# A change to a kernel

A Trainium2 kernel in raw Bass. Each change is traced through the code before it is run; then its result is given, and at the end why.

## The inputs

From the reference program:

~~~python
D_MODEL = 1024
BATCH = 1
SEQ = 256
DEPTH = 2
BLOCK = 128
MLA_HEADS = 8
MLA_NOPE = 64
MLA_ROPE = 32
MLA_V = 64
MLA_Q_RANK = 256
MLA_KV_RANK = 128
ROPE_BASE = 10000.0
CONV_CH = 256
CONV_GROUPS = 4
CONV_WIDTH = 31
SWA_HEADS = 4
SWA_KV_HEADS = 2
SWA_HEAD_DIM = 64
WINDOW = 128
MLA_OUT = MLA_HEADS * MLA_V
SWA_OUT = SWA_HEADS * SWA_HEAD_DIM
D_MIX = MLA_OUT + CONV_CH + SWA_OUT
IN_SPLITS = (MLA_Q_RANK, MLA_KV_RANK, MLA_ROPE, 2 * CONV_CH,
             SWA_HEADS * SWA_HEAD_DIM, SWA_KV_HEADS * SWA_HEAD_DIM, SWA_KV_HEADS * SWA_HEAD_DIM)
D_IN = 256 + 128 + 32 + 512 + 256 + 128 + 128
N_SUBKEYS = 128
N_EXPERTS = N_SUBKEYS * N_SUBKEYS
PEER_HEADS = 8
PEER_QDIM = 256
PEER_TOPK = 16
DN_ALPHA = (2 * DEPTH) ** 0.25
DN_BETA = (8 * DEPTH) ** -0.25
EPS = 1e-6
ADA_SCALE = 0.1
kernel_name = "hybrid_mla_conformer_swa_peer_deepnorm"
_drawn_inputs = setup_inputs
def setup_inputs(seed: int = 0) -> dict:
    key = jax.random.key(seed)
    ks = jax.random.split(key, 32)
    f32 = jnp.float32
    L, D = DEPTH, D_MODEL
    def nrm(k, shape, scale):
        return jax.random.normal(k, shape, f32) * scale
    def gain(k, shape):
        return 1.0 + 0.02 * jax.random.normal(k, shape, f32)
    return {
        "x": nrm(ks[0], (BATCH, SEQ, D), 1.0),
        "c": nrm(ks[1], (BATCH, D), 1.0),
        "w_ada": nrm(ks[2], (L, D, 6 * D), ADA_SCALE * D ** -0.5),
        "b_ada": nrm(ks[3], (L, 6 * D), 0.02),
        "w_in": nrm(ks[4], (L, D, D_IN), D ** -0.5),
        "g_q": gain(ks[5], (L, MLA_Q_RANK)),
        "w_uq": nrm(ks[6], (L, MLA_Q_RANK, MLA_HEADS * (MLA_NOPE + MLA_ROPE)), MLA_Q_RANK ** -0.5),
        "g_kv": gain(ks[7], (L, MLA_KV_RANK)),
        "w_ukv": nrm(ks[8], (L, MLA_KV_RANK, MLA_HEADS * (MLA_NOPE + MLA_V)), MLA_KV_RANK ** -0.5),
        "w_dw": nrm(ks[9], (L, CONV_WIDTH, CONV_CH), CONV_WIDTH ** -0.5),
        "b_dw": nrm(ks[10], (L, CONV_CH), 0.02),
        "g_conv": gain(ks[11], (L, CONV_CH)),
        "b_conv": nrm(ks[12], (L, CONV_CH), 0.02),
        "w_pw": nrm(ks[13], (L, CONV_CH, CONV_CH), CONV_CH ** -0.5),
        "b_pw": nrm(ks[14], (L, CONV_CH), 0.02),
        "sinks": nrm(ks[15], (L, SWA_HEADS), 1.0),
        "w_o": nrm(ks[16], (L, D_MIX, D), DN_BETA * D_MIX ** -0.5),
        "g_ln1": gain(ks[17], (L, D)),
        "b_ln1": nrm(ks[18], (L, D), 0.02),
        "w_pq": nrm(ks[19], (L, D, PEER_HEADS * PEER_QDIM), D ** -0.5),
        "sub_keys": nrm(ks[20], (L, PEER_HEADS, 2, N_SUBKEYS, PEER_QDIM // 2), (PEER_QDIM // 2) ** -0.5),
        "u_tab": nrm(ks[21], (L, N_EXPERTS, D), D ** -0.5),
        "v_tab": nrm(ks[22], (L, N_EXPERTS, D), DN_BETA),
        "g_ln2": gain(ks[23], (L, D)),
        "b_ln2": nrm(ks[24], (L, D), 0.02),
    }
def setup_inputs(seed=0):
    import zlib
    import numpy as np
    out = dict(_drawn_inputs(seed))
    spreads = {}
    factors = {'g_q': 4.278, 'g_kv': 3.329, 'g_conv': 2.699, 'b_conv': 3.123, 'sinks': 5.752}
    for name, (base, spread) in spreads.items():
        noise = np.random.default_rng([zlib.crc32(name.encode()), seed]).standard_normal(out[name].shape)
        drawn = base * np.exp(spread * noise) if base else spread * noise
        out[name] = __import__('jax').numpy.asarray(drawn.astype(out[name].dtype))
    for name, factor in factors.items():
        out[name] = (out[name] * factor).astype(out[name].dtype)
    return out
~~~

## The kernel

This version passes the check below. Parts that the changes do not touch are left out, as marked.

~~~python
import concourse.bass as bass
from concourse import mybir
from concourse.alu_op_type import AluOpType as ALU
from contextlib import ExitStack
F32 = mybir.dt.float32
U32 = mybir.dt.uint32
ACT = mybir.ActivationFunctionType
AX = mybir.AxisListType
P = 128
LAYERS = 2
D = 1024
SEQ = 256
TB = SEQ // P
KC = D // P
Q_RANK, KV_RANK, ROPE, CONV, TAPS = 256, 128, 32, 256, 31
MH, NOPE, MV = 8, 64, 64
QK = NOPE + ROPE
SH, SKV, SD = 4, 2, 64
AH = MH + SH
O_CQ, O_CKV, O_KR, O_CONV = 0, 256, 384, 416
O_QS, O_KS, O_VS = 928, 1184, 1312
D_IN = 1440
PROJ_N = D_IN // 3
CC = CONV // P
PAD = TAPS - 1
PH, PK, TOPK, NSUB = 8, 128, 16, 128
NEXP = NSUB * NSUB
GROUPS = PH * TB
ADA_N = 6 * D // GROUPS
ALPHA = float((2 * LAYERS) ** 0.25)
EPS = 1e-6
MLA_SCALE = float(QK) ** -0.5
SWA_SCALE = float(SD) ** -0.5
LOWEST = -3.0e38
MASKED = -1.0e30
SH1, SC1, GT1, SH2, SC2, GT2 = range(6)
RECTS = [(0, 1, 16), (1, 1, 8), (2, 2, 5), (4, 4, 3), (8, 8, 1)]
NCAND = sum(na * nb for _, na, nb in RECTS)
C_ID = 0
C_FULL = C_ID + P
C_BAND = C_FULL + 2 * P
C_COS = C_BAND + 2 * P
C_SIN = C_COS + TB * ROPE // 2
C_IOTA = C_SIN + TB * ROPE // 2
C_ONES = C_IOTA + NCAND
C_HALF = C_ONES + P
C_END = C_HALF + 2
UR = 4
VR = 4
SPAN = 4
PICKS = GROUPS * TOPK
U_TURN = PICKS + UR
V_TURN = PICKS + VR
DVE_STEPS = 35
PICK_PARTS = 8
SMALL_LOADS = 10
ADA_C = ADA_N // P
ADA_FIRST = 6
COLS_B = 6 * KC
GT1_ROW, SC2_ROW, SH2_ROW, GT2_ROW = range(4)
TICK = [None]
def hold(eng, sem, value):
    eng.wait_ge(sem, value)
    if not isinstance(value, int):
        eng.sem_inc(TICK[0], 1)
class Chain:
    def __init__(self, eng, sem):
        self.eng, self.sem, self.base, self.n = eng, sem, 0, 0
    def __call__(self, ins):
        ins.then_inc(self.sem, 1)
        self.n += 1
    def sync(self):
        hold(self.eng, self.sem, self.base + self.n)
def retrieval_loop(eng, body, chain=None, steps=0):
    spans = GROUPS // SPAN
    start = chain.base + chain.n if chain else 0
    with eng.Fori(0, spans - 1) as it:
        for j in range(SPAN):
            if chain:
                chain.base, chain.n = it * (SPAN * steps) + (start + j * steps), 0
            body(it, it * SPAN + j, j, False)
            if chain:
                assert chain.n == steps, chain.n
    if chain:
        chain.base, chain.n = start + (spans - 1) * SPAN * steps, 0
    for j in range(SPAN):
        body(spans - 1, (spans - 1) * SPAN + j, j, True)
def build(nc, x, c, w_ada, b_ada, w_in, g_q, w_uq, g_kv, w_ukv, w_dw, b_dw, g_conv, b_conv, w_pw,
          b_pw, sinks, w_o, g_ln1, b_ln1, w_pq, sub_keys, u_tab, v_tab, g_ln2, b_ln2, consts, out):
    ctx = ExitStack()
    with ctx:
        def sb(name, shape, dt=F32):
            return ctx.enter_context(nc.sbuf_tensor(name, shape, dt))
        cst = sb("cst", [P, C_END])
        win = sb("win", [P, KC * D_IN])
        ring = sb("ring", [P, UR + VR, D])
# ... lines 97 to 99 left out
        modc = sb("modc", [P, LAYERS, COLS_B])
# ... lines 101 to 107 left out
        ccol = sb("ccol", [P, KC])
# ... lines 109 to 129 left out
        eidf = sb("eidf", [P, TOPK])
        best = sb("best", [P, TB, TOPK])
        nbest = sb("nbest", [P, TB])
        warm = sb("warm", [P, TB])
        uidx = sb("uidx", [P, TB, TOPK], U32)
        vidx = sb("vidx", [P, TB, TOPK], U32)
        gexp = sb("gexp", [P, TB, TOPK])
        gsum = sb("gsum", [P, TB])
        ginv = sb("ginv", [P, TB])
        dots = sb("dots", [P, TB, TOPK])
        gel = sb("gel", [P, TB, TOPK])
        coef = sb("coef", [P, TB, TOPK])
        diag = sb("diag", [P, VR, P])
        ident = cst[:, C_ID:C_ID + P]
        full_mask = cst[:, C_FULL:C_FULL + 2 * P]
        band_mask = cst[:, C_BAND:C_BAND + 2 * P]
# ... lines 146 to 148 left out
        zero_row = cst[0:1, C_FULL:C_FULL + P]
        any_row = cst[0:1, 0:512]
        iota_row = cst[:, C_IOTA:C_IOTA + NCAND]
        def view(t, lo, *shape):
            n = 1
            for d in shape:
                n *= d
            ap = t[:, lo:lo + n]
            if len(shape) == 2:
                return ap.rearrange("p (a b) -> p a b", a=shape[0])
            if len(shape) == 3:
                return ap.rearrange("p (a b c) -> p a b c", a=shape[0], b=shape[1])
            return ap
        def rows(ap, parts, shape):
            return ap[0:parts].rearrange("p (a b) -> p a b", a=shape)
        def over(ap, n):
            return ap.unsqueeze(1).to_broadcast([P, n, ap.shape[1]])
        def each(ap, n):
            return ap.unsqueeze(2).to_broadcast([P, ap.shape[1], n])
        win_w = view(win, 0, KC, D_IN)
        wo_w = view(wo, 0, KC, D)
        lnr = lnr3[:, 0:2, :]
        ada_w = [view(wo, t * KC * ADA_N, KC, ADA_N) for t in range(2)]
# ... lines 172 to 187 left out
        S = view(win, 5632, AH, 2 * P)
# ... lines 189 to 197 left out
        eq = view(junk, 0, TOPK // 2, NCAND)
        pb = [ctx.enter_context(nc.psum_tensor(f"pb{i}", [P, 512], F32)) for i in range(8)]
        Y = [(pb[0], pb[1]), (pb[2], pb[3])]
        Q_BANK, QS_BANK, ADA_BANK = pb[4], pb[5], (pb[6], pb[7])
        def mcol(l, part, k):
            return modc[:, l, part * KC + k:part * KC + k + 1]
        sum_batches = [(range(ADA_FIRST), pb[6]), (range(6, 12), pb[2]), (range(12, 13), pb[7]), (range(13, 16), pb[0])]
        sums_behind_projection = {1: (6,), 2: (7,), 3: (8,), 4: (9,), 5: (10, 11)}
        sums_behind_qkv, sums_behind_scores = (12,), (13, 14, 15)
        POOL_CHUNKS, POOL_BATCH = 6, 4
        IN_SPAN = POOL_CHUNKS + 1
        def in_span(j):
            left, groups = GROUPS - IN_SPAN, SPAN - 1
            return range(IN_SPAN + left * j // groups, IN_SPAN + left * (j + 1) // groups) if j < groups else range(0)
        def ada_tile(i):
            lo = KC * ADA_N
            return (view(win, 0, KC, ADA_N), view(win, lo, KC, ADA_N), view(win, 2 * lo, KC, ADA_N),
                    view(rr, 0, KC, ADA_N), view(rr, lo, KC, ADA_N))[i] if i < 5 else ada_w[i % 2]
        def pool_tile(i):
            tiles = (view(lnr3[:, :, :].rearrange("p a n -> p (a n)"), 0, KC, ADA_N), ada_w[0], ada_w[1])
            return tiles[(0, 0, 0, 1, 2, 0)[i]]
        def pool_place(i):
            if i < POOL_BATCH:
                return mods[:, :, :].rearrange("p a n -> p (a n)")[:, i * ADA_N:(i + 1) * ADA_N]
            return view(rr, 6976 + (i - POOL_BATCH) * ADA_N, ADA_N)
        def terms_place(i):
            if i == 14:
                return view(rr, 6976 + 2 * ADA_N, ADA_N)
            return h[:, i % 2, (i // 2 % 2) * 512:(i // 2 % 2) * 512 + ADA_N]
# ... lines 227 to 230 left out
        conv_col_made conv_act conv_pw_made conv_pw_out sc_made mask_out max_ready exp_out pT_made
        pT_out o_made o_out oT_made oT_out mix_made ln1_done h2_ready h2T_made h2T_out sk_made sk_out
        gained var_ready root_out q_made q_out qT_made qT_out s_made s_out wpq_in0 wpq_in1 idx_ready picks_ready
        gate_out u_used gelu_out coef_ready vidx_ready diag_ready v_used y_made ln2_done
        out_stored""".split()
        s = {n: ctx.enter_context(nc.semaphore(n)) for n in names}
        TICK[0] = s["tick"]
        first_in = [ctx.enter_context(nc.semaphore(f"first_in{i}")) for i in range(ADA_FIRST)]
        u_in = [ctx.enter_context(nc.semaphore(f"u_in{i}")) for i in range(UR)]
        v_in = [ctx.enter_context(nc.semaphore(f"v_in{i}")) for i in range(VR)]
# ... lines 241 to 244 left out
        def _(sp):
            sp.dma_start(cst[:, :], consts).then_inc(s["consts_in"], 16)
            sp.dma_start(ccol[:, :], c.rearrange("b (k p) -> p (b k)", p=P), allow_slow_non_contiguous=True).then_inc(s["c_in"], 16)
            def load_small(l):
                got = s["small_in"]
                sp.dma_start(wuq, w_uq[l].rearrange("(k p) n -> p k n", p=P)).then_inc(got, 16)
                sp.dma_start(wukv, w_ukv[l]).then_inc(got, 16)
                sp.dma_start(wpw, w_pw[l].rearrange("(k p) n -> p k n", p=P)).then_inc(got, 16)
                sp.dma_start(cols[:, 0:2], g_q[l].rearrange("(k p) -> p k", p=P), allow_slow_non_contiguous=True).then_inc(got, 16)
                sp.dma_start(cols[:, 2:3], g_kv[l].rearrange("(k p) -> p k", p=P), allow_slow_non_contiguous=True).then_inc(got, 16)
                for j, w in enumerate((b_dw, g_conv, b_conv, b_pw)):
                    sp.dma_start(cols[:, 3 + 2 * j:5 + 2 * j], w[l].rearrange("(k p) -> p k", p=P),
                                 allow_slow_non_contiguous=True).then_inc(got, 16)
                sp.dma_start(sinkb[:, :], sinks[l:l + 1, :].to_broadcast([P, SH])).then_inc(got, 16)
            def wpq_load(l, hd):
                src = w_pq[l].rearrange("(k p) n -> p k n", p=P)[:, :, hd * 2 * PK:(hd + 1) * 2 * PK]
                sp.dma_start(wpq_w[hd % 2], src).then_inc(s[f"wpq_in{hd % 2}"], 16)
            def ln_load(l, gain, offset):
                for j, w in enumerate((gain, offset)):
                    sp.dma_start(lnr[:, j, :], w[l:l + 1, :].to_broadcast([P, D])).then_inc(s["ln_in"], 16)
# ... lines 265 to 269 left out
            def chunk_load(i):
                got = first_in[i] if i < ADA_FIRST else s[f"ada_in{i % 2}"]
                sp.dma_start(ada_tile(i), w_ada[0].rearrange("(k p) n -> p k n", p=P)[:, :, i * ADA_N:(i + 1) * ADA_N]
                             ).then_inc(got, 16)
            def next_load(i, to, got):
                sp.dma_start(to, w_ada[1].rearrange("(k p) n -> p k n", p=P)[:, :, i * ADA_N:(i + 1) * ADA_N]
                             ).then_inc(got, 16)
            def pool_load(i):
                next_load(i, pool_tile(i), s[f"pool_in{i % 3}"])
# ... lines 279 to 352 left out
        def _(pool):
            asked = gained = 0
            def reciprocal_roots(lo, n, times):
                nonlocal asked
                for _ in range(times):
                    asked += 1
                    pool.wait_ge(s["var_ready"], asked)
                    nc.gpsimd.tensor_tensor(stat[:, lo:lo + n], stat[:, lo:lo + n],
                                            cst[:, C_HALF:C_HALF + n], ALU.pow).then_inc(s["root_out"], 1)
# ... lines 362 to 375 left out
            def gain_and_offset(t, done):
                nonlocal gained
                nc.gpsimd.tensor_tensor(xs[:, t, :], xs[:, t, :], lnr[:, 0, :], ALU.mult).then_inc(s["gained"], 1)
                gained += 1
                pool.wait_ge(s["gained"], gained)
                nc.gpsimd.tensor_tensor(xs[:, t, :], xs[:, t, :], lnr[:, 1, :], ALU.add).then_inc(done, 1)
            for l in range(LAYERS):
# ... lines 383 to 397 left out
                def gather_u(i, t, k):
                    hold(pool, s["u_used"], i * TOPK + (U_TURN * l + k + 1))
                    nc.gpsimd.indirect_dma_start(
                        out=ring[:, k % UR, :], out_offset=None, in_=u_flat,
                        in_offset=bass.IndirectOffsetOnAxis(ap=uidx[:, t, k:k + 1], axis=0)
                    ).then_inc(u_in[k % UR], 16)
                def gather_v(i, t, k):
                    hold(pool, s["v_used"], i * TOPK + (V_TURN * l + k + 1))
                    nc.gpsimd.indirect_dma_start(
                        out=ring[:, UR + k % VR, :], out_offset=None, in_=v_flat,
                        in_offset=bass.IndirectOffsetOnAxis(ap=vidx[:, t, k:k + 1], axis=0)
                    ).then_inc(v_in[k % VR], 16)
                def body(it, i, j, last):
                    more = not (last and j == SPAN - 1)
                    if more:
                        hold(pool, s["idx_ready"], i + (GROUPS * l + 2))
                    hold(pool, s["vidx_ready"], i + (GROUPS * l + 1))
                    for k in range(TOPK):
                        if more:
                            gather_u(i + 1, (j + 1) % TB, k)
                        gather_v(i, j % TB, k)
                pool.wait_ge(s["idx_ready"], GROUPS * l + 1)
                for k in range(TOPK):
                    gather_u(0, 0, k)
# ... lines 422 to 429 left out
        def _(act):
            copy = nc.scalar.copy
            f = nc.scalar.activation
            def sums_out(n):
                chunks, bank = sum_batches[n]
                act.wait_ge(s["ada_made"], chunks[-1] + 1)
                lo, m = chunks[0] * ADA_C, len(chunks) * ADA_C
                copy(modc[:, 0, lo:lo + m], bank[:, 0:m]).then_inc(s["ada_out"], len(chunks))
            def pool_sums_out(n, bank):
                lo, hi = ((0, POOL_BATCH), (POOL_BATCH, POOL_CHUNKS))[n]
                act.wait_ge(s["pool_made"], n + 1)
                copy(modc[:, 1, lo * ADA_C:hi * ADA_C], bank[:, 0:(hi - lo) * ADA_C]).then_inc(s["pool_out"], 1)
            def late_out(i):
                act.wait_ge(s["late_made"], i - POOL_CHUNKS + 1)
                copy(modc[:, 1, i * ADA_C:(i + 1) * ADA_C], ADA_BANK[i % 2][:, 0:ADA_C]).then_inc(s["late_out"], 1)
            def rows_out(l, part, banks):
                act.wait_ge(s["rep_made"], 4 * l + part + 1)
                for n in range(2):
                    e = copy(mods[:, part, n * 512:(n + 1) * 512], banks[n][:, :])
                e.then_inc(s["rep_out"], 1)
            act.wait_ge(s["c_in"], 16)
            f(ccol[:, :], ccol[:, :], ACT.Silu).then_inc(s["cs_ready"], 1)
            act.wait_ge(s["cols_made"], 1)
            nb, nl = LAYERS * COLS_B, 4 * LAYERS * KC
            copy(colT[:, 0:nb], pb[0][:, 0:nb])
            copy(colT[:, nb:nb + nl], pb[1][:, 0:nl]).then_inc(s["cols_out"], 1)
            sums_out(0)
            for l in range(LAYERS):
# ... lines 458 to 554 left out
                for b in range(4):
                    act.wait_ge(s["sk_made"], 4 * l + b + 1)
                    copy(skT[:, 4 * b:4 * b + 4, :], rows(pb[4 + b], P, 4)).then_inc(s["sk_out"], 1)
                def query_out(g):
                    hold(act, s["q_made"], g + (GROUPS * l + 1))
                    copy(qrow[:, :], Q_BANK[:, 0:2 * PK]).then_inc(s["q_out"], 1)
                    hold(act, s["qT_made"], g + (GROUPS * l + 1))
                    copy(qT2[:, :, :], rows(QS_BANK[:, 0:2 * P], P, 2)).then_inc(s["qT_out"], 1)
                def scores_out(g, t):
                    hold(act, s["s_made"], g + (GROUPS * l + 1))
                    copy(sc[:, t, :, :], rows(QS_BANK[:, 2 * P:4 * P], P, 2)).then_inc(s["s_out"], 1)
                def gate_exp(g, t):
                    hold(act, s["picks_ready"], g + (GROUPS * l + 1))
                    f(gexp[:, t, :], best[:, t, :], ACT.Exp, bias=nbest[:, t:t + 1],
                      accum_out=gsum[:, t:t + 1]).then_inc(s["gate_out"], 1)
                    f(warm[:, t:t + 1], cst[:, C_HALF:C_HALF + 1], ACT.Gelu)
                def gelu(g, t):
                    hold(act, s["u_used"], g * TOPK + (U_TURN * l + UR + TOPK))
                    f(gel[:, t, :], dots[:, t, :], ACT.Gelu).then_inc(s["gelu_out"], 1)
                def diagonals(i, t, ks):
                    for k in ks:
                        hold(act, s["v_used"], i * TOPK + (V_TURN * l + k + 1))
                        f(diag[:, k % VR, :], ident, ACT.Copy, scale=coef[:, t, k:k + 1]
                          ).then_inc(s["diag_ready"], 1)
                def body(it, i, j, last):
                    t = j % TB
                    hold(act, s["coef_ready"], i + (GROUPS * l + 1))
                    asks = not (last and j + 3 >= SPAN)
                    diagonals(i, t, range(12))
                    if asks:
                        query_out(i + 3)
                    diagonals(i, t, (12,))
                    if asks:
                        hold(act, s["idx_ready"], i + (GROUPS * l + 2))
                        scores_out(i + 3, (j + 3) % TB)
                    diagonals(i, t, (13,))
                    if not (last and j + 2 >= SPAN):
                        gate_exp(i + 2, t)
                    diagonals(i, t, (14, 15))
                    if last and l == 0:
                        for n in in_span(j):
                            late_out(n)
                    if not (last and j + 1 >= SPAN):
                        gelu(i + 1, (j + 1) % TB)
                for g in range(3):
# ... lines 600 to 609 left out
                    if g == 2:
                        act.wait_ge(s["idx_ready"], GROUPS * l + 1)
                    scores_out(g, t)
                rows_out(l, GT2_ROW, ADA_BANK)
                gate_exp(0, 0)
                gate_exp(1, 1)
                gelu(0, 0)
# ... lines 617 to 621 left out
        def _(dve):
# ... lines 623 to 641 left out
            def gain_and_offset(to, t, gain, offset, done):
                chain(v.tensor_tensor(to[:, t, :], xs[:, t, :], gain, ALU.mult))
                chain.sync()
                v.tensor_tensor(to[:, t, :], to[:, t, :], offset, ALU.add).then_inc(done, 1)
            def add_offsets(l, lo, hi):
                chain(v.tensor_tensor(modc[:, l, lo:hi], modc[:, l, lo:hi],
                                      colT[:, l * COLS_B + lo:l * COLS_B + hi], ALU.add))
                chain.sync()
            def ln_cols(which, l):
                lo = LAYERS * COLS_B + (which * LAYERS + l) * KC
                return colT[:, lo:lo + KC]
            def fold(l, scale, shift, gain, offset):
                scale = modc[:, l, scale * KC:(scale + 1) * KC]
                shift = modc[:, l, shift * KC:(shift + 1) * KC]
                chain(v.scalar_tensor_tensor(lift[:, :], scale, 1.0, offset, ALU.add, ALU.mult))
                chain.sync()
                chain(v.tensor_tensor(shift, shift, lift[:, :], ALU.add))
                chain(v.scalar_tensor_tensor(scale, scale, 1.0, gain, ALU.add, ALU.mult))
                chain.sync()
            def norm_stats(src, n):
                parts = max(1, n // 512)
                for q in range(parts):
                    chain(v.bn_stats(stat[:, 6 * q:6 * q + 6], src[:, q * (n // parts):(q + 1) * (n // parts)]))
                chain.sync()
                chain(v.bn_aggr(stat[:, 12:14], stat[:, 0:6 * parts]))
                chain.sync()
                v.tensor_scalar(stat[:, 13:14], stat[:, 13:14], EPS, None, ALU.add).then_inc(s["var_ready"], 1)
                roots[0] += 1
                dve.wait_ge(s["root_out"], roots[0])
# ... lines 671 to 693 left out
            for l in range(LAYERS):
# ... lines 695 to 845 left out
                def picks(g, t, part):
                    chain.sync()
                    if part == 0:
                        hold(dve, s["s_out"], g + (GROUPS * l + 1))
                        for q in range(2):
                            chain(v.max(top[:, q, 0:8], sc[:, t, q, :]))
                        chain.sync()
                        for q in range(2):
                            chain(v.max_index(topi[:, q, 0:8], top[:, q, 0:8], sc[:, t, q, :]))
                    elif part == 1:
                        for q in range(2):
                            chain(v.match_replace(sc[:, t, q, :], top[:, q, 0:8], sc[:, t, q, :], LOWEST))
                        chain.sync()
                        for q in range(2):
                            chain(v.max(top[:, q, 8:16], sc[:, t, q, :]))
                    elif part == 2:
                        for q in range(2):
                            chain(v.max_index(topi[:, q, 8:16], top[:, q, 8:16], sc[:, t, q, :]))
                        pairs(cand, top)
                        chain.sync()
                        chain(v.tensor_copy(topf[:, :, :], topi[:, :, :]))
                        chain(v.max(best[:, t, 0:8], cand[:, :]))
                    elif part == 3:
                        chain(v.tensor_scalar(topf[:, 0, :], topf[:, 0, :], float(NSUB), float(NEXP * l),
                                              ALU.mult, ALU.add))
                        chain(v.max_index(pos[:, 0:8], best[:, t, 0:8], cand[:, :]))
                        chain.sync()
                        chain(v.match_replace(cand[:, :], best[:, t, 0:8], cand[:, :], LOWEST))
                        pairs(cide, topf)
                    elif part == 4:
                        chain(v.max(best[:, t, 8:16], cand[:, :]))
                        chain.sync()
                        chain(v.max_index(pos[:, 8:16], best[:, t, 8:16], cand[:, :]))
                        v.tensor_scalar(nbest[:, t:t + 1], best[:, t, 0:1], -1.0, None, ALU.mult
                                        ).then_inc(s["picks_ready"], 1)
                        chain.sync()
                        chain(v.tensor_copy(posf[:, :], pos[:, :]))
                    elif part < 7:
                        lo = (part - 5) * (TOPK // 2)
                        cut = slice(lo, lo + TOPK // 2)
                        chain(v.tensor_tensor(eq, each(posf[:, cut], NCAND), over(iota_row, TOPK // 2), ALU.is_equal))
                        chain.sync()
                        chain(v.tensor_tensor(eq, eq, over(cide[:, :], TOPK // 2), ALU.mult))
                        chain.sync()
                        chain(v.tensor_reduce(eidf[:, cut], eq, AX.X, ALU.add))
                    else:
                        v.tensor_copy(uidx[:, t, :], eidf[:, :]).then_inc(s["idx_ready"], 1)
                def pairs(to, of):
                    lo = 0
                    for a, na, nb in RECTS:
                        chain(v.tensor_tensor(rows(to[:, lo:lo + na * nb], P, na), each(of[:, 0, a:a + na], nb),
                                              over(of[:, 1, 0:nb], na), ALU.add))
                        lo += na * nb
                def product(g, t, k):
                    uses = TOPK // UR
                    hold(dve, u_in[k % UR], (g * uses) * 16 + 16 * (GROUPS * uses * l + k // UR + 1))
                    v.scalar_tensor_tensor(ring[:, k % UR, :], ring[:, k % UR, :], 1.0, h[:, t, :], ALU.mult,
                                           ALU.mult, accum_out=dots[:, t, k:k + 1]).then_inc(s["u_used"], 1)
                def coefficients(g, t):
                    hold(dve, s["gate_out"], g + (GROUPS * l + 1))
                    chain(v.reciprocal(ginv[:, t:t + 1], gsum[:, t:t + 1]))
                    hold(dve, s["gelu_out"], g + (GROUPS * l + 1))
                    chain.sync()
                    v.scalar_tensor_tensor(coef[:, t, :], gel[:, t, :], ginv[:, t:t + 1], gexp[:, t, :],
                                           ALU.mult, ALU.mult).then_inc(s["coef_ready"], 1)
                def body(it, i, j, last):
                    t = (j + 1) % TB
                    if not (last and j + 1 >= SPAN):
                        for k in range(TOPK):
                            product(i + 1, t, k)
                            if k == 4:
                                hold(dve, s["v_used"], i * TOPK + (V_TURN * l + VR))
                                hold(dve, s["idx_ready"], i + (GROUPS * l + 2))
                                v.tensor_copy(vidx[:, t, :], uidx[:, t, :]).then_inc(s["vidx_ready"], 1)
                            if k < PICK_PARTS and not (last and j + 2 >= SPAN):
                                picks(i + 2, j % TB, k)
                        coefficients(i + 1, t)
                dve.wait_ge(s["h2_ready"], TB * (l + 1))
                for part in range(PICK_PARTS):
                    picks(0, 0, part)
                dve.sem_inc(s["u_used"], UR)
                dve.wait_ge(s["idx_ready"], GROUPS * l + 1)
                v.tensor_copy(vidx[:, 0, :], uidx[:, 0, :]).then_inc(s["vidx_ready"], 1)
                for k in range(TOPK):
                    product(0, 0, k)
                    if k < PICK_PARTS:
# ... lines 932 to 934 left out
                dve.wait_ge(s["ln1_done"], TB * (l + 1))
                dve.wait_ge(s["rep_out"], 4 * l + GT2_ROW + 1)
                if l + 1 < LAYERS:
                    dve.wait_ge(s["pool_out"], 2)
                    dve.wait_ge(s["late_out"], GROUPS - POOL_CHUNKS)
                    add_offsets(l + 1, 0, COLS_B)
                    fold(l + 1, SC1, SH1, ln_cols(2, l), ln_cols(3, l))
# ... lines 942 to 945 left out
                for t in range(TB):
                    dve.wait_ge(s["y_made"], TB * l + t + 1)
                    if l + 1 < LAYERS:
                        layer_norm(t, Y[t], mods[:, GT2_ROW, :], s["xn_ready"])
# ... lines 950 to 954 left out
        def _(pe):
            mm = nc.tensor.matmul
            tr = nc.tensor.transpose
            def late(i):
                pe.wait_ge(s[f"late_in{i % 2}"], 16 * ((i - POOL_CHUNKS) // 2 + 1))
                if i > POOL_CHUNKS + 1:
                    pe.wait_ge(s["late_out"], i - POOL_CHUNKS - 1)
                for m in range(ADA_C):
                    for k in range(KC):
                        e = mm(ADA_BANK[i % 2][:, m:m + 1], ada_w[i % 2][:, k, m * P:(m + 1) * P], ccol[:, k:k + 1],
                               start=k == 0, stop=k == KC - 1)
                e.then_inc(s["late_made"], 1)
            def pool_sums(chunks, bank):
                pe.wait_ge(s["pool_terms"], chunks[-1] + 1)
                for q in chunks:
                    for m in range(ADA_C):
                        col = (q - chunks[0]) * ADA_C + m
                        e = mm(bank[:, col:col + 1], pool_place(q)[:, m * P:(m + 1) * P], ones_col, start=True, stop=True)
                e.then_inc(s["pool_made"], 1)
            def sums(chunks):
                for i in chunks:
                    batch, bank = next(b for b in sum_batches if i in b[0])
                    pe.wait_ge(s["terms_ready"], i + 1)
                    for m in range(ADA_C):
                        col = (i - batch[0]) * ADA_C + m
                        e = mm(bank[:, col:col + 1], terms_place(i)[:, m * P:(m + 1) * P], ones_col, start=True, stop=True)
                    e.then_inc(s["ada_made"], 1)
            def spread(l, part, of, banks):
                for k in range(KC):
                    e = mm(banks[k // 4][:, (k % 4) * P:(k % 4 + 1) * P], mcol(l, of, k).to_broadcast([P, P]), ident,
                           start=True, stop=True)
                e.then_inc(s["rep_made"], 1)
# ... lines 987 to 989 left out
            n = 4 * LAYERS * KC
            tr(pb[1][:, 0:n], raw_ln, ident[0:n, 0:n]).then_inc(s["cols_made"], 1)
            sums(range(ADA_FIRST))
            pe.wait_ge(s["cols_out"], 1)
            for l in range(LAYERS):
# ... lines 995 to 1077 left out
                def scores(t, a, to):
                    n = P if t == 0 else 2 * P
                    q_, k_, w = (qTh[0:QK, a], kTh[0:QK, a], QK) if a < MH else \
                        (qsT[0:SD, a - MH], ksT[0:SD, (a - MH) // 2], SD)
                    return mm(to, q_[:, t * P:(t + 1) * P], k_[:, 0:n], start=True, stop=True)
# ... lines 1083 to 1097 left out
                def outputs(t):
                    for a in range(AH):
                        to = pb[0][:, a * MV:(a + 1) * MV] if a < MH else pb[1][:, (a - MH) * SD:(a - MH + 1) * SD]
                        for kb in range(0 if t else 1, 2):
                            blk = t if kb else 0
                            val = vrows[blk][:, a, :] if a < MH else \
                                proj[:, blk, O_VS + (a - MH) // 2 * SD:O_VS + ((a - MH) // 2 + 1) * SD]
                            e = mm(to, pT[:, a, kb, :], val, start=kb == 0 or t == 0, stop=kb == 1)
                    e.then_inc(s["o_made"], 1)
# ... lines 1107 to 1139 left out
                def output_product(t, n, ks, first=False, last=False):
                    for k in ks:
                        e = mm(pb[2 * t + n][:, :], oT[:, k, t * P:(t + 1) * P], wo_w[:, k, n * 512:(n + 1) * 512],
                               start=first and k == ks[0], stop=last and k == ks[-1])
                    return e
# ... lines 1145 to 1170 left out
                spread(l, SH2_ROW, SH2, pb[5:7])
                output_product(1, 1, range(KC), first=True, last=True).then_inc(s["mix_made"], 1)
                if l == 0:
                    pe.wait_ge(s["hn_ready"], 1)
# ... lines 1175 to 1181 left out
                pe.wait_ge(s["sk_out"], 4 * (l + 1))
                def query_products(g, t, slot, turn, ks):
                    if ks[0] == 0:
                        hold(pe, s[f"wpq_in{slot}"], turn)
                        if not (isinstance(g, int) and g == 0):
                            hold(pe, s["s_out"], g + GROUPS * l)
                    for k in ks:
                        e = mm(Q_BANK[:, 0:2 * PK], hT[:, k, t * P:(t + 1) * P], wpq_w[slot][:, k, :],
                               start=k == 0, stop=k == KC - 1)
                    if ks[-1] == KC - 1:
                        e.then_inc(s["q_made"], 1)
                def query_transposes(g):
                    hold(pe, s["q_out"], g + (GROUPS * l + 1))
                    for q in range(2):
                        e = tr(QS_BANK[:, q * P:(q + 1) * P], qrow[:, q * PK:(q + 1) * PK], ident)
                    e.then_inc(s["qT_made"], 1)
                def query_scores(g, head):
                    hold(pe, s["qT_out"], g + (GROUPS * l + 1))
                    for q in range(2):
                        keys = skT[:, bass.ds(head * 2 + q, 1), :].rearrange("p a n -> p (a n)")
                        e = mm(QS_BANK[:, (2 + q) * P:(3 + q) * P], qT2[:, q, :], keys, start=True, stop=True)
                    e.then_inc(s["s_made"], 1)
                def weigh(i, t, k):
                    uses = TOPK // VR
                    hold(pe, v_in[k % VR], (i * uses) * 16 + 16 * (GROUPS * uses * l + k // VR + 1))
                    hold(pe, s["diag_ready"], i * TOPK + (PICKS * l + k + 1))
                    for n in range(2):
                        e = mm(Y[t][n][:, :], diag[:, k % VR, :], ring[:, UR + k % VR, n * 512:(n + 1) * 512],
                               start=False, stop=False)
                    e.then_inc(s["v_used"], 1)
                def body(it, i, j, last):
                    t = j % TB
                    asks = not (last and j + 3 >= SPAN)
                    hd = (j + 3) // TB
                    for k in range(TOPK):
                        if asks and 4 <= k < 8:
                            query_products(i + 3, (j + 3) % TB, hd % 2,
                                           it * 16 + 16 * (PH // 2 * l + (j + 3) // SPAN + 1),
                                           range(2 * k - 8, 2 * k - 6))
                        weigh(i, t, k)
                        if asks and k == 8:
                            query_transposes(i + 3)
                        if asks and k == 9:
                            query_scores(i + 3, it * (SPAN // TB) + hd)
                        if last and l == 0 and k in (7, 10, 13)[:len(in_span(j))]:
                            late(in_span(j)[(k - 7) // 3])
                    if last and j >= SPAN - TB:
                        for n in range(2):
                            e = mm(Y[t][n][:, :], zero_row, any_row, start=False, stop=True)
                        e.then_inc(s["y_made"], 1)
                for g in range(3):
                    t = g % TB
# ... lines 1234 to 1241 left out
                    query_products(g, t, (g // TB) % 2, 16 * (PH // 2 * l + 1), range(KC))
                    query_transposes(g)
                    query_scores(g, g // TB)
                for t in range(TB):
                    for n in range(2):
                        e = mm(Y[t][n][:, :], zero_row, any_row, start=True, stop=False)
                spread(l, GT2_ROW, GT2, ADA_BANK)
                pe.wait_ge(s["rep_out"], 4 * l + GT2_ROW + 1)
                if l == 0:
                    for i in range(POOL_CHUNKS, IN_SPAN):
                        late(i)
                pe.sem_inc(s["v_used"], VR)
                retrieval_loop(pe, body)
def shape_constants(np):
    k = np.zeros((P, C_END), np.float32)
    i, j = np.arange(P)[:, None], np.arange(P)[None, :]
    k[:, C_ID:C_ID + P] = i == j
    own = np.where(j <= i, 0.0, MASKED)
    k[:, C_FULL + P:C_FULL + 2 * P] = own
    k[:, C_BAND:C_BAND + P] = np.where(j > i, 0.0, MASKED)
    k[:, C_BAND + P:C_BAND + 2 * P] = own
    half = ROPE // 2
    inv = (1.0 / (np.float32(10000.0) ** (np.arange(0, ROPE, 2, dtype=np.float32) / np.float32(ROPE)))).astype(np.float32)
    for t in range(TB):
        ang = (np.arange(t * P, (t + 1) * P, dtype=np.float32)[:, None] * inv[None, :]).astype(np.float32)
        k[:, C_COS + t * half:C_COS + (t + 1) * half] = np.cos(ang)
        k[:, C_SIN + t * half:C_SIN + (t + 1) * half] = np.sin(ang)
    k[:, C_IOTA:C_IOTA + NCAND] = np.arange(NCAND)
    k[:, C_ONES:C_ONES + P] = 1.0
    k[:, C_HALF:C_HALF + 2] = -0.5
    return k
_INS = ["x", "c", "w_ada", "b_ada", "w_in", "g_q", "w_uq", "g_kv", "w_ukv", "w_dw", "b_dw", "g_conv", "b_conv",
        "w_pw", "b_pw", "sinks", "w_o", "g_ln1", "b_ln1", "w_pq", "sub_keys", "u_tab", "v_tab", "g_ln2", "b_ln2"]
def kernel(**inputs):
# ... lines 1276 to 1281 left out
    for name in _INS:
        a = _np.ascontiguousarray(inputs[name])
        arrays[f"in_{name}"] = a
        args.append(nc.dram_tensor(f"in_{name}", a.shape, _mybir.dt.from_np(a.dtype), kind="ExternalInput").ap())
    k = shape_constants(_np)
    arrays["in_consts"] = k
    args.append(nc.dram_tensor("in_consts", k.shape, _mybir.dt.float32, kind="ExternalInput").ap())
    args.append(nc.dram_tensor("out_0", (1, SEQ, D), _mybir.dt.float32, kind="ExternalOutput").ap())
# ... lines 1290 to 1293 left out
~~~

## The check

Each version is built for the chip and then run in the instruction-level simulator with its race detector on. The run must end, and the outputs must be finite and agree with the reference within bounds. A version can fail by a data race, a semaphore race, a deadlock, NaN or inf, wrong values, a read of memory that it has not written, or a refusal by the build. The simulator fills memory that was never written with NaN and refuses most reads of bytes that still belong to an earlier tile.

## Change 1, to the kernel above

~~~diff
--- before.py
+++ after.py
@@ -44,14 +44,22 @@
 C_IOTA = C_SIN + TB * ROPE // 2
 C_ONES = C_IOTA + NCAND
 C_HALF = C_ONES + P
-C_END = C_HALF + 2
+TOKS = P // TOPK
+RUNS = P // TOKS
+QUAD = 32
+PER_QUAD = QUAD // TOKS
+C_LOW = C_HALF + 2
+C_HIGH = C_LOW + TOKS
+C_COLUMN = C_HIGH + RUNS
+C_END = C_COLUMN + PER_QUAD * QUAD
+Z_IDX, Z_COEF = 0, RUNS
 UR = 4
 VR = 4
 SPAN = 4
 PICKS = GROUPS * TOPK
 U_TURN = PICKS + UR
 V_TURN = PICKS + VR
-DVE_STEPS = 35
+DVE_STEPS = 36
 PICK_PARTS = 8
 SMALL_LOADS = 10
 ADA_C = ADA_N // P
@@ -132,14 +140,16 @@
         nbest = sb("nbest", [P, TB])
         warm = sb("warm", [P, TB])
         uidx = sb("uidx", [P, TB, TOPK], U32)
-        vidx = sb("vidx", [P, TB, TOPK], U32)
+        vidx = sb("vidx", [P, TB, RUNS], U32)
         gexp = sb("gexp", [P, TB, TOPK])
         gsum = sb("gsum", [P, TB])
         ginv = sb("ginv", [P, TB])
         dots = sb("dots", [P, TB, TOPK])
         gel = sb("gel", [P, TB, TOPK])
         coef = sb("coef", [P, TB, TOPK])
-        diag = sb("diag", [P, VR, P])
+        spread_idx = sb("spread_idx", [P, TOKS, TOPK])
+        spread_coef = sb("spread_coef", [P, TOKS, TOPK])
+        place = sb("place", [P, TB, RUNS, QUAD])
         ident = cst[:, C_ID:C_ID + P]
         full_mask = cst[:, C_FULL:C_FULL + 2 * P]
         band_mask = cst[:, C_BAND:C_BAND + 2 * P]
@@ -149,6 +159,9 @@
         zero_row = cst[0:1, C_FULL:C_FULL + P]
         any_row = cst[0:1, 0:512]
         iota_row = cst[:, C_IOTA:C_IOTA + NCAND]
+        low_mask = cst[:, C_LOW:C_LOW + TOKS]
+        high_mask = cst[:, C_HIGH:C_HIGH + RUNS]
+        column_mask = cst[:, C_COLUMN:C_COLUMN + PER_QUAD * QUAD].rearrange("p (s m) -> p s m", s=PER_QUAD)
         def view(t, lo, *shape):
             n = 1
             for d in shape:
@@ -198,7 +211,9 @@
         eq = view(junk, 0, TOPK // 2, NCAND)
         pb = [ctx.enter_context(nc.psum_tensor(f"pb{i}", [P, 512], F32)) for i in range(8)]
         Y = [(pb[0], pb[1]), (pb[2], pb[3])]
-        Q_BANK, QS_BANK, ADA_BANK = pb[4], pb[5], (pb[6], pb[7])
+        Q_BANK, QS_BANK, ADA_BANK, Z_BANK = pb[4], pb[5], pb[6], pb[7]
+        def run_of(k):
+            return PER_QUAD * (k % (P // QUAD)) + k // (P // QUAD)
         def mcol(l, part, k):
             return modc[:, l, part * KC + k:part * KC + k + 1]
         sum_batches = [(range(ADA_FIRST), pb[6]), (range(6, 12), pb[2]), (range(12, 13), pb[7]), (range(13, 16), pb[0])]
@@ -231,7 +246,7 @@
         conv_col_made conv_act conv_pw_made conv_pw_out sc_made mask_out max_ready exp_out pT_made
         pT_out o_made o_out oT_made oT_out mix_made ln1_done h2_ready h2T_made h2T_out sk_made sk_out
         gained var_ready root_out q_made q_out qT_made qT_out s_made s_out wpq_in0 wpq_in1 idx_ready picks_ready
-        gate_out u_used gelu_out coef_ready vidx_ready diag_ready v_used y_made ln2_done
+        gate_out u_used gelu_out coef_ready vidx_ready idx_spread idx_turned coef_turned place_ready v_used y_made ln2_done
         out_stored""".split()
         s = {n: ctx.enter_context(nc.semaphore(n)) for n in names}
         TICK[0] = s["tick"]
@@ -405,7 +420,7 @@
                     hold(pool, s["v_used"], i * TOPK + (V_TURN * l + k + 1))
                     nc.gpsimd.indirect_dma_start(
                         out=ring[:, UR + k % VR, :], out_offset=None, in_=v_flat,
-                        in_offset=bass.IndirectOffsetOnAxis(ap=vidx[:, t, k:k + 1], axis=0)
+                        in_offset=bass.IndirectOffsetOnAxis(ap=vidx[:, t, run_of(k):run_of(k) + 1], axis=0)
                     ).then_inc(v_in[k % VR], 16)
                 def body(it, i, j, last):
                     more = not (last and j == SPAN - 1)
@@ -441,7 +456,7 @@
                 copy(modc[:, 1, lo * ADA_C:hi * ADA_C], bank[:, 0:(hi - lo) * ADA_C]).then_inc(s["pool_out"], 1)
             def late_out(i):
                 act.wait_ge(s["late_made"], i - POOL_CHUNKS + 1)
-                copy(modc[:, 1, i * ADA_C:(i + 1) * ADA_C], ADA_BANK[i % 2][:, 0:ADA_C]).then_inc(s["late_out"], 1)
+                copy(modc[:, 1, i * ADA_C:(i + 1) * ADA_C], ADA_BANK[:, 0:ADA_C]).then_inc(s["late_out"], 1)
             def rows_out(l, part, banks):
                 act.wait_ge(s["rep_made"], 4 * l + part + 1)
                 for n in range(2):
@@ -571,26 +586,15 @@
                 def gelu(g, t):
                     hold(act, s["u_used"], g * TOPK + (U_TURN * l + UR + TOPK))
                     f(gel[:, t, :], dots[:, t, :], ACT.Gelu).then_inc(s["gelu_out"], 1)
-                def diagonals(i, t, ks):
-                    for k in ks:
-                        hold(act, s["v_used"], i * TOPK + (V_TURN * l + k + 1))
-                        f(diag[:, k % VR, :], ident, ACT.Copy, scale=coef[:, t, k:k + 1]
-                          ).then_inc(s["diag_ready"], 1)
                 def body(it, i, j, last):
                     t = j % TB
-                    hold(act, s["coef_ready"], i + (GROUPS * l + 1))
                     asks = not (last and j + 3 >= SPAN)
-                    diagonals(i, t, range(12))
                     if asks:
                         query_out(i + 3)
-                    diagonals(i, t, (12,))
-                    if asks:
                         hold(act, s["idx_ready"], i + (GROUPS * l + 2))
                         scores_out(i + 3, (j + 3) % TB)
-                    diagonals(i, t, (13,))
                     if not (last and j + 2 >= SPAN):
                         gate_exp(i + 2, t)
-                    diagonals(i, t, (14, 15))
                     if last and l == 0:
                         for n in in_span(j):
                             late_out(n)
@@ -610,7 +614,7 @@
                     if g == 2:
                         act.wait_ge(s["idx_ready"], GROUPS * l + 1)
                     scores_out(g, t)
-                rows_out(l, GT2_ROW, ADA_BANK)
+                rows_out(l, GT2_ROW, (ADA_BANK, Z_BANK))
                 gate_exp(0, 0)
                 gate_exp(1, 1)
                 gelu(0, 0)
@@ -890,6 +894,10 @@
                         chain(v.tensor_reduce(eidf[:, cut], eq, AX.X, ALU.add))
                     else:
                         v.tensor_copy(uidx[:, t, :], eidf[:, :]).then_inc(s["idx_ready"], 1)
+                        if not (isinstance(g, int) and g == 0):
+                            hold(dve, s["idx_turned"], g + GROUPS * l)
+                        v.tensor_tensor(spread_idx[:, :, :], over(eidf[:, :], TOKS), each(low_mask, TOPK), ALU.mult
+                                        ).then_inc(s["idx_spread"], 1)
                 def pairs(to, of):
                     lo = 0
                     for a, na, nb in RECTS:
@@ -906,17 +914,33 @@
                     chain(v.reciprocal(ginv[:, t:t + 1], gsum[:, t:t + 1]))
                     hold(dve, s["gelu_out"], g + (GROUPS * l + 1))
                     chain.sync()
-                    v.scalar_tensor_tensor(coef[:, t, :], gel[:, t, :], ginv[:, t:t + 1], gexp[:, t, :],
-                                           ALU.mult, ALU.mult).then_inc(s["coef_ready"], 1)
+                    chain(v.scalar_tensor_tensor(coef[:, t, :], gel[:, t, :], ginv[:, t:t + 1], gexp[:, t, :],
+                                                 ALU.mult, ALU.mult))
+                    chain.sync()
+                    v.tensor_tensor(spread_coef[:, :, :], over(coef[:, t, :], TOKS), each(low_mask, TOPK), ALU.mult
+                                    ).then_inc(s["coef_ready"], 1)
+                def turn_indices(g, t):
+                    hold(dve, s["idx_turned"], g + (GROUPS * l + 1))
+                    v.tensor_copy(vidx[:, t, :], Z_BANK[:, Z_IDX:Z_IDX + RUNS]).then_inc(s["vidx_ready"], 1)
+                def placements(g, t):
+                    hold(dve, s["coef_turned"], g + (GROUPS * l + 1))
+                    for c in range(P // QUAD):
+                        lo = c * PER_QUAD
+                        e = v.tensor_tensor(place[:, t, lo:lo + PER_QUAD, :], column_mask,
+                                            each(Z_BANK[:, Z_COEF + lo:Z_COEF + lo + PER_QUAD], QUAD), ALU.mult)
+                    e.then_inc(s["place_ready"], 1)
                 def body(it, i, j, last):
                     t = (j + 1) % TB
+                    if last and j + 1 >= SPAN:
+                        placements(i, j % TB)
                     if not (last and j + 1 >= SPAN):
                         for k in range(TOPK):
                             product(i + 1, t, k)
+                            if k == 0:
+                                placements(i, j % TB)
                             if k == 4:
                                 hold(dve, s["v_used"], i * TOPK + (V_TURN * l + VR))
-                                hold(dve, s["idx_ready"], i + (GROUPS * l + 2))
-                                v.tensor_copy(vidx[:, t, :], uidx[:, t, :]).then_inc(s["vidx_ready"], 1)
+                                turn_indices(i + 1, t)
                             if k < PICK_PARTS and not (last and j + 2 >= SPAN):
                                 picks(i + 2, j % TB, k)
                         coefficients(i + 1, t)
@@ -924,8 +948,7 @@
                 for part in range(PICK_PARTS):
                     picks(0, 0, part)
                 dve.sem_inc(s["u_used"], UR)
-                dve.wait_ge(s["idx_ready"], GROUPS * l + 1)
-                v.tensor_copy(vidx[:, 0, :], uidx[:, 0, :]).then_inc(s["vidx_ready"], 1)
+                turn_indices(0, 0)
                 for k in range(TOPK):
                     product(0, 0, k)
                     if k < PICK_PARTS:
@@ -957,11 +980,11 @@
             tr = nc.tensor.transpose
             def late(i):
                 pe.wait_ge(s[f"late_in{i % 2}"], 16 * ((i - POOL_CHUNKS) // 2 + 1))
-                if i > POOL_CHUNKS + 1:
-                    pe.wait_ge(s["late_out"], i - POOL_CHUNKS - 1)
+                if i > POOL_CHUNKS:
+                    pe.wait_ge(s["late_out"], i - POOL_CHUNKS)
                 for m in range(ADA_C):
                     for k in range(KC):
-                        e = mm(ADA_BANK[i % 2][:, m:m + 1], ada_w[i % 2][:, k, m * P:(m + 1) * P], ccol[:, k:k + 1],
+                        e = mm(ADA_BANK[:, m:m + 1], ada_w[i % 2][:, k, m * P:(m + 1) * P], ccol[:, k:k + 1],
                                start=k == 0, stop=k == KC - 1)
                 e.then_inc(s["late_made"], 1)
             def pool_sums(chunks, bank):
@@ -1201,18 +1224,33 @@
                         keys = skT[:, bass.ds(head * 2 + q, 1), :].rearrange("p a n -> p (a n)")
                         e = mm(QS_BANK[:, (2 + q) * P:(3 + q) * P], qT2[:, q, :], keys, start=True, stop=True)
                     e.then_inc(s["s_made"], 1)
+                def turn_index(g):
+                    hold(pe, s["idx_spread"], g + (GROUPS * l + 1))
+                    if not (isinstance(g, int) and g == 0):
+                        hold(pe, s["vidx_ready"], g + GROUPS * l)
+                    mm(Z_BANK[:, Z_IDX:Z_IDX + RUNS], spread_idx[:, :, :].rearrange("p a k -> p (a k)"), high_mask,
+                       start=True, stop=True).then_inc(s["idx_turned"], 1)
+                def turn_coef(g):
+                    hold(pe, s["coef_ready"], g + (GROUPS * l + 1))
+                    hold(pe, s["vidx_ready"], g + (GROUPS * l + 1))
+                    mm(Z_BANK[:, Z_COEF:Z_COEF + RUNS], spread_coef[:, :, :].rearrange("p a k -> p (a k)"), high_mask,
+                       start=True, stop=True).then_inc(s["coef_turned"], 1)
                 def weigh(i, t, k):
                     uses = TOPK // VR
+                    if k == 0:
+                        hold(pe, s["place_ready"], i + (GROUPS * l + 1))
                     hold(pe, v_in[k % VR], (i * uses) * 16 + 16 * (GROUPS * uses * l + k // VR + 1))
-                    hold(pe, s["diag_ready"], i * TOPK + (PICKS * l + k + 1))
+                    lo = QUAD * (run_of(k) // PER_QUAD)
                     for n in range(2):
-                        e = mm(Y[t][n][:, :], diag[:, k % VR, :], ring[:, UR + k % VR, n * 512:(n + 1) * 512],
-                               start=False, stop=False)
+                        e = mm(Y[t][n][lo:lo + QUAD, :], place[:, t, run_of(k), :],
+                               ring[:, UR + k % VR, n * 512:(n + 1) * 512],
+                               start=False, stop=False, tile_position=(0, lo))
                     e.then_inc(s["v_used"], 1)
                 def body(it, i, j, last):
                     t = j % TB
                     asks = not (last and j + 3 >= SPAN)
                     hd = (j + 3) // TB
+                    turn_coef(i)
                     for k in range(TOPK):
                         if asks and 4 <= k < 8:
                             query_products(i + 3, (j + 3) % TB, hd % 2,
@@ -1221,6 +1259,8 @@
                         weigh(i, t, k)
                         if asks and k == 8:
                             query_transposes(i + 3)
+                        if k == 11 and not (last and j + 2 >= SPAN):
+                            turn_index(i + 2)
                         if asks and k == 9:
                             query_scores(i + 3, it * (SPAN // TB) + hd)
                         if last and l == 0 and k in (7, 10, 13)[:len(in_span(j))]:
@@ -1242,15 +1282,18 @@
                     query_products(g, t, (g // TB) % 2, 16 * (PH // 2 * l + 1), range(KC))
                     query_transposes(g)
                     query_scores(g, g // TB)
+                turn_index(0)
                 for t in range(TB):
                     for n in range(2):
                         e = mm(Y[t][n][:, :], zero_row, any_row, start=True, stop=False)
-                spread(l, GT2_ROW, GT2, ADA_BANK)
+                pe.wait_ge(s["vidx_ready"], GROUPS * l + 1)
+                spread(l, GT2_ROW, GT2, (ADA_BANK, Z_BANK))
                 pe.wait_ge(s["rep_out"], 4 * l + GT2_ROW + 1)
                 if l == 0:
                     for i in range(POOL_CHUNKS, IN_SPAN):
                         late(i)
                 pe.sem_inc(s["v_used"], VR)
+                turn_index(1)
                 retrieval_loop(pe, body)
 def shape_constants(np):
     k = np.zeros((P, C_END), np.float32)
@@ -1269,6 +1312,10 @@
     k[:, C_IOTA:C_IOTA + NCAND] = np.arange(NCAND)
     k[:, C_ONES:C_ONES + P] = 1.0
     k[:, C_HALF:C_HALF + 2] = -0.5
+    k[:, C_LOW:C_LOW + TOKS] = i % TOKS == np.arange(TOKS)[None, :]
+    k[:, C_HIGH:C_HIGH + RUNS] = i // TOKS == np.arange(RUNS)[None, :]
+    m = np.arange(PER_QUAD * QUAD)[None, :]
+    k[:, C_COLUMN:C_END] = m % QUAD == TOKS * (m // QUAD) + i // TOPK
     return k
 _INS = ["x", "c", "w_ada", "b_ada", "w_in", "g_q", "w_uq", "g_kv", "w_ukv", "w_dw", "b_dw", "g_conv", "b_conv",
         "w_pw", "b_pw", "sinks", "w_o", "g_ln1", "b_ln1", "w_pq", "sub_keys", "u_tab", "v_tab", "g_ln2", "b_ln2"]
~~~

### Trace

1. Hunks in order.
- Constants: TOKS=8, RUNS=16, QUAD=32, PER_QUAD=4; `cst` grows by 8+16+128=152 columns; DVE_STEPS 35 to 36.
- Buffers: `vidx` [P,2,16]; `diag` goes; `spread_idx`, `spread_coef` [P,8,16] and `place` [P,2,16,32] come.
- Banks: ADA_BANK becomes pb[6] alone; Z_BANK is pb[7]; `run_of`.
- Semaphores: `diag_ready` goes; `idx_spread`, `idx_turned`, `coef_turned`, `place_ready` come.
- Pool: `gather_v` indexes by `run_of(k)`.
- ACT: `diagonals` and its waits go, also the `coef_ready` wait.
- DVE: spreading, `turn_indices`, `placements`.
- PE: `late` on one bank, `turn_index`, `turn_coef`, 32-column `weigh`.
- `shape_constants`: three masks.

2. Is the index transposition right? The stationary operand has column a*16+k holding eid[p,k] where p%8==a; `high_mask` has p//8==r. Output[a*16+k, r] is the sum over p, with one nonzero term: p=8r+a. So partition 37 (a=2, k=5), r=3 holds pick 5 of token 26. Every value is below 32768 and multiplied by 1, so fp32 holds it. Shapes: lhsT [128,128], rhs [128,16], out [128,16]. Right.

3. Does `place` send rows to the right token? `column_mask[p,s,m]` is 1 at m = 8s + p//16. For run 3, partition 37: m=24+2=26 in quadrant 0, token 26. For run 13: `lo`=32*3=96, s=1, m=8+a, token 96+8+a = 8*13+a. `run_of` for k=0..5 gives 0,4,8,12,1,5, and k=15 gives 15; it is a permutation. The gather and `weigh` use the same `run_of(k)`. All 16 picks of each token are summed by contraction over p.

4. Operand legality. `weigh` has lhsT [128,32], output partitions `lo:lo+32`, `tile_position=(0, lo)` with lo in 0,32,64,96. The Trainium skill (TensorE, packing) has the column tile follow the output's start partition, and operands start at row 0. The Y banks are opened by a 128-partition `zero_row` matmul with start=True, which sets the bits of all four quadrants, so start=False adds. `placements` has one PSUM input, [P,4,32] against [P,4,32], and writes SBUF. `vidx` is U32 from PSUM fp32, written to SBUF. The spreads are [P,8,16] on both inputs. Nothing on GpSimd touches PSUM.

5. Does the chain count hold? picks: 4+4+9+8+3+3+3=34; coefficients was 1, total 35. Now reciprocal and coef are both chained: 36. The other new DVE instructions are unchained. The count agrees.

6. Same-engine hazards on DVE. `spread_coef` reads `coef` after `chain.sync()`. `spread_idx` reads `eidf` after the sync opening part 7. `eidf` is next written in part 5 at k=5, after `turn_indices` at k=4 waited for `idx_turned`, which follows the spread. In the prologue `turn_indices(0, 0)` lies between picks(0) and picks(1).

7. Are `spread_idx` and `spread_coef` overwritten while PE reads? picks(g) part 7 holds `idx_turned` >= g+16l, so group g-1 has been read. For g=0 of layer 1, `turn_indices(15)` had waited for 16. `coefficients(i+1)` comes after `placements(i)`, which waits for `coef_turned` i+1. Both are covered. `place[:, t]` was last read by the weighs of i-2; `turn_coef(i)` is later on PE, and the skill says MATMULs complete in program order.

8. Can PE write Z_BANK while DVE or ACT reads it? The same bank collides even at disjoint columns.
- `turn_coef(i)`: vidx_ready i+1 covers the read of group i; the read of i+1 at k=4 follows `placements(i)`, hence `coef_turned` i+1.
- `turn_index(i+2)` at k=11: the coefficient read is covered by `place_ready` at weigh k=0; the index read of i+1 by `vidx_ready` i+2.
- GT2 spread: `pe.wait_ge(s["vidx_ready"], GROUPS * l + 1)` precedes it; `rep_out` precedes `turn_index(1)`.
- `turn_index(0)`: skT's copy out of pb[7] is covered by `sk_out`.
The index of i+1 sits in columns 0..15 when `turn_coef(i)` starts with start=True. Only bits are cleared, not data, so the later copy reads sound values.

9. Do the counts meet? Index turns per layer: 0, 1, and i+2 for i=0..13, that is 16. vidx copies: 0 and i+1 for i=0..14, 16. Coefficient turns and placements: 16 each; the last body places before its empty branch. Offsets of GROUPS*l match.

10. Deadlock, prologue. picks(0) has no new hold, so `idx_ready` 1 arrives; ACT finishes scores_out(2); PE issues `turn_index(0)`; DVE copies vidx; PE spreads GT2; ACT copies rows; PE adds VR to `v_used` and waits `idx_spread` 2. picks(1) needs only `idx_turned` 1 and gathers of u(0), which need no PE weigh. `turn_coef(0)` then waits for coefficients(0), fed by ACT gelu(0). It proceeds.

11. Deadlock, middle body i=6. DVE: product(7,0), then `placements(6)` waits for PE's first instruction of body 6, whose inputs come from DVE body 5. At k=4, `idx_turned` 8 came from PE body 5, k=11. picks(8) part 7 needs `idx_turned` 8, already met. PE at k=11 needs `idx_spread` 9, reached at DVE k=7, needing gather_u(7,7), which sits behind gather_v(6,6), needing weigh(6,2). coefficients(7) needs gather_u(7,15), behind gather_v(6,14), needing weigh(6,10), before k=11. No cycle.

12. Last span, `late` on one bank. At i=12, chunks 7,8,9 run at k=7,10,13. late(8) waits `late_out` 2, ACT's late_out(7), behind query_out(15), scores_out(15) and gate_exp(14). PE supplies q by k=7 and scores at k=9, both before k=10; picks(14) part 4 is at DVE k=4, its gathers behind weighs done. For i=13, gate_exp(15) needs DVE k=4, whose `idx_turned` 15 came in body 12. For i=14, ACT has no gate or query before late_out(13..15). gelu(15) follows, and PE needs it only in body 15. The layer-0 late_out(6) lies in lines left out; the earlier code's end wait for 10 outputs needs it too.

13. ACT's removed waits. gate_exp(i+2) rewrites `gexp` and `gsum`, read by coefficients(i). `picks_ready` i+3 rises in DVE body i, after coefficients(i) was chained and synced. gelu(i+1) rewrites `gel`, last read by coefficients(i-1); `u_used` for i+1 is later on DVE. `sc` keeps its `idx_ready` hold.

14. `vidx[:, t]` is rewritten after `v_used` shows all weighs of groups below i, so the gathers of i-1 are done. The removed `idx_ready` hold is implied by `idx_turned`.

15. Space grows by 608+4096+1024-2048=3680 bytes per partition; the total cannot be formed. Lines left out around the pool sums could index ADA_BANK, which the print does not settle.

16. Weighing: no printed line gives a fault. The riskiest new access is PE's write of Z_BANK beside DVE's reads of it; `hold(pe, s["vidx_ready"], g + GROUPS * l)` with weigh's `place_ready` hold closes it. The remaining doubt is space, the fp32 column tile under the builder, and unseen uses of ADA_BANK. The forecast is a pass.

Verdict before the run: it passes the check (chance of passing: 79 in 100).

### Result

The version passed the check. It also gave the right result on a Trainium2 chip.

## Why change 1 passed

A near version failed with a data race:

~~~text
PsumBankConflict: PSUM bank conflict (core 0): DVE READ(pb4) and the earlier PE WRITE(pb4) both use PSUM bank 4, partitions 0-31, and nothing orders them: the earlier instruction is PE instruction #493 and engine DVE is only synchronized with PE instructions through #483.
Prior Instruction I-7845 :  PE Matmult out=[dt.float32@pb4_set:[[512, 128], [1, 256]]] in=[dt.float32@wpq_set+2304:[[4096, 128], [1, 256]], dt.float32@hT_set+384:[[2048, 128], [1, 128]]] start_tensor_calc=False stop_tensor_calc=False tile_size=(128, 128) tile_position=(0, 0) 
[cut]
~~~

From that version to this one (the hunks that bear on the fault; 3 others are left out):

~~~diff
--- before.py
+++ after.py
@@ -53,5 +53,5 @@
 C_COLUMN = C_HIGH + RUNS
 C_END = C_COLUMN + PER_QUAD * QUAD
-Z_IDX, Z_COEF = 2 * P, 2 * P + RUNS
+Z_IDX, Z_COEF = 0, RUNS
 UR = 4
 VR = 4
@@ -212,5 +212,5 @@
         pb = [ctx.enter_context(nc.psum_tensor(f"pb{i}", [P, 512], F32)) for i in range(8)]
         Y = [(pb[0], pb[1]), (pb[2], pb[3])]
-        Q_BANK, QS_BANK, ADA_BANK = pb[4], pb[5], (pb[6], pb[7])
+        Q_BANK, QS_BANK, ADA_BANK, Z_BANK = pb[4], pb[5], pb[6], pb[7]
         def run_of(k):
             return PER_QUAD * (k % (P // QUAD)) + k // (P // QUAD)
@@ -922,5 +922,5 @@
                 def turn_indices(g, t):
                     hold(dve, s["idx_turned"], g + (GROUPS * l + 1))
-                    v.tensor_copy(vidx[:, t, :], Q_BANK[:, Z_IDX:Z_IDX + RUNS]).then_inc(s["vidx_ready"], 1)
+                    v.tensor_copy(vidx[:, t, :], Z_BANK[:, Z_IDX:Z_IDX + RUNS]).then_inc(s["vidx_ready"], 1)
                 def placements(g, t):
                     hold(dve, s["coef_turned"], g + (GROUPS * l + 1))
@@ -928,5 +928,5 @@
                         lo = c * PER_QUAD
                         e = v.tensor_tensor(place[:, t, lo:lo + PER_QUAD, :], column_mask,
-                                            each(Q_BANK[:, Z_COEF + lo:Z_COEF + lo + PER_QUAD], QUAD), ALU.mult)
+                                            each(Z_BANK[:, Z_COEF + lo:Z_COEF + lo + PER_QUAD], QUAD), ALU.mult)
                     e.then_inc(s["place_ready"], 1)
                 def body(it, i, j, last):
@@ -1229,9 +1229,10 @@
                     if not (isinstance(g, int) and g == 0):
                         hold(pe, s["vidx_ready"], g + GROUPS * l)
-                    mm(Q_BANK[:, Z_IDX:Z_IDX + RUNS], spread_idx[:, :, :].rearrange("p a k -> p (a k)"), high_mask,
+                    mm(Z_BANK[:, Z_IDX:Z_IDX + RUNS], spread_idx[:, :, :].rearrange("p a k -> p (a k)"), high_mask,
                        start=True, stop=True).then_inc(s["idx_turned"], 1)
                 def turn_coef(g):
                     hold(pe, s["coef_ready"], g + (GROUPS * l + 1))
-                    mm(Q_BANK[:, Z_COEF:Z_COEF + RUNS], spread_coef[:, :, :].rearrange("p a k -> p (a k)"), high_mask,
+                    hold(pe, s["vidx_ready"], g + (GROUPS * l + 1))
+                    mm(Z_BANK[:, Z_COEF:Z_COEF + RUNS], spread_coef[:, :, :].rearrange("p a k -> p (a k)"), high_mask,
                        start=True, stop=True).then_inc(s["coef_turned"], 1)
                 def weigh(i, t, k):
@@ -1286,5 +1287,6 @@
                     for n in range(2):
                         e = mm(Y[t][n][:, :], zero_row, any_row, start=True, stop=False)
-                spread(l, GT2_ROW, GT2, ADA_BANK)
+                pe.wait_ge(s["vidx_ready"], GROUPS * l + 1)
+                spread(l, GT2_ROW, GT2, (ADA_BANK, Z_BANK))
                 pe.wait_ge(s["rep_out"], 4 * l + GT2_ROW + 1)
                 if l == 0:
~~~

The riskiest point is where the transposed indices and coefficients sit in PSUM. DVE must read them while PE goes on writing other results. `Z_BANK = pb[7]` keeps this right: inside the retrieval loop PE writes that bank only in `turn_index` and `turn_coef`. Holds on `vidx_ready`, and `place_ready` at `weigh` k=0, put each write behind DVE's previous read. The GT2 spread also uses it, between `pe.wait_ge(s["vidx_ready"], GROUPS * l + 1)` and the `rep_out` wait.

The near version kept both results in `Q_BANK`, pb4. The printed PE matmul writes 256 columns there with `start_tensor_calc=False`, slot 1, t=1. That is the k=1 product of `query_products(3, ...)` in body 0. Counting back ten matmuls (two query products, eight for `weigh` k=0..3) makes #483 likely `turn_coef(0)`. `placements(0)` precedes `weigh` k=0 through `place_ready`, so the unordered DVE read is likely `turn_indices(1, 1)`; the message does not name it. Nothing made `query_products` wait for that copy.

The rule is in the message and the Trainium skill's PSUM page: two engines on one bank and quadrant need an order, disjoint columns included. The late sums had to shrink to one bank, so `late` waits for one more `late_out`.

The trace in hindsight. The forecast was right. Step 8 decided it: it listed PE writes to `Z_BANK` against DVE reads with their waits. Steps 2, 3, 5, 9, 11, 12 and 15 recount correctly (34 + 2 = 36; 16 turns; 3680 bytes). Step 10 is false in "picks(1) needs only `idx_turned` 1 and gathers of u(0)": part 0 also holds `s_out` at 2, already met in that prologue, so its finding stands. Steps 12 and 15 left open `late_out(6)`, the space total and unseen uses of `ADA_BANK`; the pass settles these for the simulator, and the chip run gave the right result. The trace never compared the choice of pb7 with pb4, where the query products are written.

To carry over. When a change gives small matmul results a place in PSUM that another engine reads, list every PE write to that whole bank during the read, unrelated products at other columns included, and find the wait that orders each one.
